# A change to a kernel

A Trainium2 kernel in Tile for eight cores. Each change is traced through the code before it is run; then its result is given, and at the end why.

## The inputs

From the reference program:

~~~python
D_MODEL = 1024
BATCH = 1
SEQ = 2048
DEPTH = 1
CHUNK = 64
QBLOCK = 128
EPS = 1e-6
D_MIX_A = D_MODEL
HGRN_EXPAND = 128
HGRN_HEADS = D_MIX_A // HGRN_EXPAND
HGRN_DK = HGRN_EXPAND
HGRN_DV = D_MIX_A // HGRN_HEADS
D_MIX_B = D_MODEL
SB_HEAD_DIM = 64
SB_HEADS = D_MIX_B // SB_HEAD_DIM
D_MIX = D_MIX_A + D_MIX_B
IN_WIDTHS = (HGRN_HEADS * HGRN_DK, HGRN_HEADS * HGRN_DK, D_MIX_A, D_MIX_A,
             D_MIX_B, D_MIX_B, D_MIX_B, D_MIX_B)
D_IN = sum(IN_WIDTHS)
IN_OFFSETS = tuple(int(v) for v in np.cumsum(IN_WIDTHS)[:-1])
kernel_name = "hybrid_hgrn2_stickbreaking_adaln_trunk"
_drawn_inputs = setup_float32
def setup_float32(seed: int = 0) -> dict:
    key = jax.random.key(0)
    ks = jax.random.split(key, 12)
    f32 = jnp.float32
    x = jax.random.normal(ks[0], (BATCH, SEQ, D_MODEL), f32)
    c = jax.random.normal(ks[1], (BATCH, D_MODEL), f32)
    w_ada = jax.random.normal(ks[2], (DEPTH, D_MODEL, 3 * D_MODEL), f32) * (0.5 * D_MODEL ** -0.5)
    b_ada = jax.random.normal(ks[3], (DEPTH, 3 * D_MODEL), f32) * 0.01
    norm_g = 1.0 + 0.01 * jax.random.normal(ks[4], (DEPTH, D_MODEL), f32)
    w_in = jax.random.normal(ks[5], (DEPTH, D_MODEL, D_IN), f32) * D_MODEL ** -0.5
    lb_logits = jax.random.normal(ks[6], (DEPTH, HGRN_HEADS * HGRN_DK), f32)
    hgrn_norm_g = 1.0 + 0.01 * jax.random.normal(ks[7], (DEPTH, HGRN_DV), f32)
    sb_norm_g = 1.0 + 0.01 * jax.random.normal(ks[8], (DEPTH, SB_HEAD_DIM), f32)
    w_out = jax.random.normal(ks[9], (DEPTH, D_MIX, D_MODEL), f32) * D_MIX ** -0.5
    final_g = 1.0 + 0.01 * jax.random.normal(ks[10], (D_MODEL,), f32)
    return {"x": x, "c": c, "w_ada": w_ada, "b_ada": b_ada, "norm_g": norm_g,
            "w_in": w_in, "lb_logits": lb_logits, "hgrn_norm_g": hgrn_norm_g,
            "sb_norm_g": sb_norm_g, "w_out": w_out, "final_g": final_g}
def setup_float32(seed=0):
    import zlib
    import numpy as np
    out = dict(_drawn_inputs(seed))
    spreads = {}
    factors = {'b_ada': 7.178, 'norm_g': 8.0, 'hgrn_norm_g': 8.0, 'sb_norm_g': 8.0, 'final_g': 5.845}
    for name, (base, spread) in spreads.items():
        noise = np.random.default_rng([zlib.crc32(name.encode()), seed]).standard_normal(out[name].shape)
        drawn = base * np.exp(spread * noise) if base else spread * noise
        out[name] = __import__('jax').numpy.asarray(drawn.astype(out[name].dtype))
    for name, factor in factors.items():
        out[name] = (out[name] * factor).astype(out[name].dtype)
    return out
def setup_inputs():
    return {k: jnp.asarray(v).astype(jnp.bfloat16) for k, v in setup_float32(0).items()}
~~~

## The kernel

This version passes the check below.

~~~python
import numpy as np
import ml_dtypes
from contextlib import ExitStack
import concourse.bass as bass
from concourse import mybir
F32 = mybir.dt.float32
BF = mybir.dt.bfloat16
FR = mybir.dt.float32r
U16 = mybir.dt.uint16
QDT = FR
A = mybir.ActivationFunctionType
O = mybir.AluOpType
EPS = 1e-6
D = 1024
S = 2048
GROUPS = [list(range(8))]
SLOT_BLOCK = [4, 5, 6, 2, 1, 0, 3, 7]
BQ, BK, BV, AI, AF, AQ, AG, BG = range(8)
ZMAX = 43.0
PRI = 40
LEVELS = [1, 2, 4, 8, 16, 32, 64]
def input_shard_spec():
    sh = ("core_a", "core_b", "hbm")
    return {"w_ada": (None, None, sh), "b_ada": (None, sh)}
def _constants():
    r = np.arange(128)
    ident = np.eye(128)
    tneg = -(r[:, None] >= r[None, :]).astype(np.float32)
    oneg = -np.ones((128, 128))
    mska = (r[None, :] >= r[:, None]).astype(np.float32)
    bneg = -30000.0 * np.eye(128)
    on128 = np.full((128, 128), 1.0 / 128)
    on64 = np.kron(np.eye(2), np.full((64, 64), 1.0 / 64))
    masks = [np.eye(128)]
    for h in LEVELS:
        n = r // (2 * h)
        right = (r // h) % 2
        m = (n[:, None] == n[None, :]) & (right[:, None] == 0) & (right[None, :] == 1)
        masks.append(m)
    pair = np.kron(np.ones((2, 2)), np.eye(64))
    return np.concatenate([ident, pair, tneg, oneg, mska, bneg, on128, on64] + masks, axis=1).astype(np.float32)
def kernel(tc, ins, outs):
    nc = tc.nc
    out = outs[0]
    x, w_in, w_out = ins["x"], ins["w_in"], ins["w_out"]
    pid = nc.sync.partition_id()
    consts_np = _constants().astype(ml_dtypes.bfloat16)
    nconst = consts_np.shape[1]
    cdram = nc.inline_tensor(np.ascontiguousarray(consts_np[:, 256:]), name="consts_tab")
    idram = nc.inline_tensor(np.ascontiguousarray(consts_np[:, :256]), name="ident_tab")
    with ExitStack() as es:
        cp = es.enter_context(tc.sbuf_pool(name="const", bufs=1))
        big = es.enter_context(tc.sbuf_pool(name="big", bufs=6))
        wk = es.enter_context(tc.sbuf_pool(name="work", bufs=2))
        sbp = es.enter_context(tc.sbuf_pool(name="sbp", bufs=4))
        pj = es.enter_context(tc.psum_pool(name="pj", bufs=2))
        pz = es.enter_context(tc.psum_pool(name="pz", bufs=5))
        po = es.enter_context(tc.psum_pool(name="po", bufs=1))
        nc.scalar.preload_act_table_set("natural_log_exp_and_others")
        craw = cp.tile([128, 8], BF, name="craw")
        nc.sync.dma_start(out=craw[:], in_=ins["c"][0, :].rearrange("(p k) -> p k", k=8))
        brow = cp.tile([1, 384], BF, name="brow")
        nc.scalar.dma_start(out=brow[:], in_=ins["b_ada"][0:1, :])
        wada = cp.tile([128, 8, 384], BF, name="wada", tag="fTw")
        nc.sync.dma_start(out=wada[:], in_=ins["w_ada"][0].rearrange("(p k) n -> p k n", k=8))
        xt = []
        for g in range(2):
            t = cp.tile([128, D], BF, name=f"xt{g}", tag=f"xt{g}")
            for u in range(2):
                nc.sync.dma_start(out=t[u * 64:(u + 1) * 64, :],
                                  in_=x[0, bass.ds(pid * 64 + (2 * g + u) * 512, 64), :])
            xt.append(t)
        cst = cp.tile([128, nconst], BF, name="cst")
        nc.scalar.dma_start(out=cst[:, 0:256], in_=idram[:, :])
        grow = cp.tile([16, 128], BF, name="grow")
        nc.scalar.dma_start(out=grow[0:8, :], in_=ins["norm_g"][0, :].rearrange("(k p) -> k p", p=128))
        nc.scalar.dma_start(out=grow[8:9, :], in_=ins["hgrn_norm_g"][0:1, :])
        nc.scalar.dma_start(out=grow[9:10, 0:64], in_=ins["sb_norm_g"][0:1, :])
        nc.scalar.dma_start(out=grow[9:10, 64:128], in_=ins["sb_norm_g"][0:1, :])
        nc.sync.dma_start(out=cst[:, 256:], in_=cdram[:, :])
        frow = cp.tile([1, D], BF, name="frow")
        nc.scalar.dma_start(out=frow[:], in_=ins["final_g"][:].unsqueeze(0))
        W = cp.tile([128, 8, 8, 128], BF, name="W")
        def load_w(s):
            nc.sync.dma_start(
                out=W[:, :, s, :],
                in_=w_in[0, :, bass.ds(pid * 128 + SLOT_BLOCK[s] * 1024, 128)].rearrange("(k p) n -> p k n", p=128),
            )
        def gate_w(s, src):
            nc.gpsimd.tensor_copy(out=W[0:1, 0, s, 0:1], in_=src)
            load_w(s)
        wo = {}
        def load_wo(a, rh, gate):
            t = big.tile([128, 4, D], BF, name=f"wo{a}{rh}", tag="big")
            if gate is not None:
                nc.gpsimd.tensor_copy(out=t[0:1, 0, 0:1], in_=gate)
            r0 = a * 1024 + rh * 512
            nc.sync.dma_start(out=t[:], in_=w_out[0, r0:r0 + 512, :].rearrange("(r p) n -> p r n", p=128))
            wo[a, rh] = t
        def C(i):
            return cst[:, i * 128:(i + 1) * 128]
        ident, pairc, tneg, oneg, mska, bneg, on128, on64 = [C(i) for i in range(8)]
        def bank(name="pjt"):
            return pj.tile([128, 512], F32, name=name, tag="pjt")
        epst = cp.tile([128, 1], F32, name="epst")
        nc.vector.memset(epst[:], EPS)
        one1 = cp.tile([1, 128], BF, name="one1")
        nc.vector.memset(one1[:], 1.0)
        def sigmoid_from_exp(sig, e):
            nc.scalar.activation(sig, e, A.Ln, bias=1.0)
            nc.scalar.activation(sig, sig, A.Exp, scale=-1.0)
        ee = cp.tile([128, 8], F32, name="ee")
        ec = cp.tile([128, 8], F32, name="ec")
        nc.vector.tensor_scalar(out=ee[:], in0=craw[:], scalar1=-ZMAX, scalar2=None, op0=O.max)
        nc.scalar.activation(ee[:], ee[:], A.Exp, scale=-1.0)
        sigmoid_from_exp(ec[:], ee[:])
        cact = cp.tile([128, 8], BF, name="cact")
        nc.vector.tensor_tensor(out=cact[:], in0=ec[:], in1=craw[:], op=O.mult)
        mp = bank("mp")
        for m in range(3):
            for k in range(8):
                nc.tensor.matmul(mp[:, m:m + 1], lhsT=wada[:, k, m * 128:(m + 1) * 128], rhs=cact[:, k:k + 1],
                                 start=(k == 0), stop=False)
            nc.tensor.matmul(mp[:, m:m + 1], lhsT=brow[0:1, m * 128:(m + 1) * 128], rhs=one1[0:1, 0:1],
                             start=False, stop=True)
        mine = cp.tile([128, 3], F32, name="mine")
        nc.vector.tensor_copy(mine[:], mp[:, 0:3])
        mod = cp.tile([128, 8, 3], F32, name="mod")
        modv = mod[:].rearrange("p r f -> p (r f)")
        hT = [big.tile([128, 8, 8, 64], BF, name=f"hT{t}", tag="big") for t in range(4)]
        XT = [[cp.tile([128, 2, 4, 64], BF, name=f"XT{g}{q}", tag=f"osend{2 * g + q}") for q in range(2)] for g in range(2)]
        identr = cp.tile([128, 128], FR, name="identr")
        nc.vector.tensor_copy(identr[:], ident)
        rcvs = [cp.tile([128, 8, 128], BF, name=f"rcv{t}") for t in range(3)]
        rcvs.append([cp.tile([128, 8, 64], BF, name=f"rcv3{a}") for a in range(2)])
        frs = [nc.dram_tensor(f"fr{t}", [1024, 512], BF) for t in range(2)]
        ces = ExitStack()
        cc = ces.enter_context(tc.collective(
            replica_groups=GROUPS, sems=14,
            shared_outs=[mod[:]] + [h[:] for h in hT] + [r[:] for r in rcvs[:3]]
            + [f[:, :] for f in frs]))
        sems = cc.sems
        cc.remote_dma_broadcast_einops(mod[:], mine[:], remote_sem=sems[0], repeat="R p f -> S p R f")
        cc.wait_inc(sems[0], 16, acquire=[mod[:]])
        for s_ in (BQ, BK):
            gate_w(s_, mine[0:1, 0:1])
        gps = bank("gps")
        nc.tensor.matmul(gps[:, 0:10], lhsT=grow[0:10, :], rhs=ident[0:10, 0:10], start=True, stop=True)
        gcol = cp.tile([128, 10], F32, name="gcol")
        nc.vector.tensor_copy(gcol[:], gps[:, 0:10])
        xns = []
        for g in range(2):
            junk = wk.tile([128, D], BF, name="junk", tag="junk", bufs=1)
            ss = wk.tile([128, 1], F32, name="ss")
            nc.scalar.activation(junk[:], xt[g][:], A.Square, accum_out=ss[:])
            nc.scalar.activation(ss[:], ss[:], A.Ln, bias=epst[:], scale=1.0 / D)
            nc.scalar.activation(ss[:], ss[:], A.Exp, scale=-0.5)
            xn = [sbp.tile([128, 512], FR, name="xn", tag=f"ac{g}{q}", bufs=1) for q in range(2)]
            for q in range(2):
                nc.vector.tensor_scalar(out=xn[q][:], in0=xt[g][:, q * 512:(q + 1) * 512], scalar1=ss[:],
                                        scalar2=None, op0=O.mult)
            xns.append(xn)
        s1 = cp.tile([128, 8], F32, name="s1")
        nc.vector.scalar_tensor_tensor(out=s1[:], in0=modv[:, 8:16], scalar=1.0, in1=gcol[:, 0:8],
                                       op0=O.add, op1=O.mult)
        for g in range(2):
            for q in range(2):
                tp = bank("tp")
                for kk in range(4):
                    nc.tensor.matmul(tp[:, kk * 128:(kk + 1) * 128], lhsT=xns[g][q][:, kk * 128:(kk + 1) * 128],
                                     rhs=identr[:], start=True, stop=True)
                for kk in range(4):
                    k = q * 4 + kk
                    dst = XT[g][q][:, :, kk, :]
                    src = tp[:, kk * 128:(kk + 1) * 128].rearrange("p (u t) -> p u t", u=2)
                    if q == 0:
                        nc.vector.tensor_scalar(out=dst, in0=src, scalar1=s1[:, k:k + 1], scalar2=modv[:, k:k + 1],
                                                op0=O.mult, op1=O.add)
                    else:
                        nc.scalar.activation(dst, src, A.Identity, bias=modv[:, k:k + 1], scale=s1[:, k:k + 1])
            for u in range(2):
                t = 2 * g + u
                for q in range(2):
                    cc.remote_dma_broadcast_einops(hT[t][:, :, 4 * q:4 * q + 4, :], XT[g][q][:, u, :, :],
                                                   remote_sem=sems[1 + 2 * t + q], repeat="R p k t -> S p R k t")
                for s_ in ((BV, AI), (BG, AF), (AQ, AG), ())[t]:
                    gate_w(s_, XT[g][1][0:1, u, 3, 63:64])
        for t in range(4):
            for q in range(2):
                cc.wait_inc(sems[1 + 2 * t + q], 16, acquire=[hT[t][:, :, 4 * q:4 * q + 4, :]])
        hg, sg = gcol[:, 8:9], gcol[:, 9:10]
        for g in range(2):
            xh = cp.tile([128, 2, 512], BF, name=f"xh{g}", tag=f"xt{g}")
            for u in range(2):
                for half in range(2):
                    nc.sync.dma_start(out=xh[half * 64:(half + 1) * 64, u, :],
                                      in_=x[0, bass.ds(pid * 64 + (2 * g + u) * 512, 64), half * 512:(half + 1) * 512])
            xt[g] = xh
        tnegr = cp.tile([128, 128], FR, name="tnegr")
        nc.vector.tensor_copy(tnegr[:], tneg)
        onegr = cp.tile([128, 128], FR, name="onegr")
        nc.vector.tensor_copy(onegr[:], oneg)
        pairf = cp.tile([128, 128], F32, name="pairf")
        nc.vector.tensor_copy(pairf[:], pairc)
        bqT = cp.tile([128, S], QDT, name="bqT")
        bkT = cp.tile([128, S], QDT, name="bkT")
        vi = cp.tile([128, 16, 256], BF, name="vi")
        fT = cp.tile([128, S], F32, name="fT", tag="fTw")
        kT = cp.tile([128, S], BF, name="kT")
        qT = cp.tile([128, S], BF, name="qT")
        gaT = cp.tile([128, S], BF, name="gaT")
        gbT = cp.tile([128, S], BF, name="gbT")
        def proj_T(slot, tg, evac, nrest=0):
            st = {}
            def part(k0):
                def f():
                    if k0 == 0:
                        st["ps"] = bank()
                    ps = st["ps"]
                    for k in range(k0, k0 + 4):
                        nc.tensor.matmul(ps[:].rearrange("p (r t) -> p r t", r=8), lhsT=W[:, k, slot, :],
                                         rhs=hT[tg][:, :, k, :], start=(k == 0), stop=(k == 7))
                    if k0 == 4:
                        st["rest"] = evac(ps)
                return f
            return [part(0), part(4)] + [lambda i=i: st["rest"][i]() for i in range(nrest)]
        def vi_unit(tg):
            st = {}
            def part(i):
                def f():
                    if i % 2 == 0:
                        st["ps"] = bank()
                    ps = st["ps"]
                    for k in range(8):
                        for u in range(2):
                            nc.tensor.matmul(ps[u * 64:(u + 1) * 64, (i % 2) * 256:(i % 2 + 1) * 256],
                                             lhsT=hT[tg][:, 2 * i + u, k, :],
                                             rhs=W[:, k, BV:AI + 1, :].rearrange("p a n -> p (a n)"),
                                             start=(k == 0), stop=(k == 7), skip_group_check=True)
                    if i % 2 == 1:
                        tb = tg * 4 + i - 1
                        nc.vector.tensor_copy(vi[:, tb:tb + 2, :], ps[:].rearrange("p (a n) -> p a n", a=2))
                return f
            return [part(i) for i in range(4)]
        def qkv(tg):
            sl = slice(tg * 512, (tg + 1) * 512)
            def evq(ps):
                nc.vector.tensor_scalar(out=bqT[:, sl], in0=ps[:], scalar1=0.125, scalar2=None, op0=O.mult)
            def evk(ps):
                nc.vector.tensor_copy(bkT[:, sl], ps[:])
            return proj_T(BQ, tg, evq) + proj_T(BK, tg, evk) + vi_unit(tg)
        def silu_proj(slot, tg, dst):
            sl = slice(tg * 512, (tg + 1) * 512)
            def ev(ps):
                xr = wk.tile([128, 512], BF, name="xr", bufs=2)
                nc.vector.tensor_scalar(out=xr[:], in0=ps[:], scalar1=-ZMAX, scalar2=None, op0=O.max)
                e = wk.tile([128, 512], BF, name="e_sig", bufs=2)
                def acts():
                    sig = wk.tile([128, 512], F32, name="sig", tag="f2k", bufs=3)
                    nc.scalar.activation(sig[:], xr[:], A.Exp, scale=-1.0)
                    nc.scalar.activation(sig[:], sig[:], A.Ln, bias=1.0)
                    nc.scalar.activation(e[:], sig[:], A.Exp, scale=-1.0)
                def mul():
                    nc.vector.tensor_tensor(out=dst[:, sl], in0=xr[:], in1=e[:], op=O.mult)
                return [acts, mul]
            return proj_T(slot, tg, ev, 2)
        def f_proj(tg):
            sl = slice(tg * 512, (tg + 1) * 512)
            def ev(ps):
                e = wk.tile([128, 512], F32, name="e_f", tag="f2k", bufs=3)
                nc.vector.tensor_scalar(out=e[:], in0=ps[:], scalar1=-ZMAX, scalar2=None, op0=O.max)
                def acts():
                    nc.scalar.activation(e[:], e[:], A.Exp, scale=-1.0)
                    sigmoid_from_exp(fT[:, sl], e[:])
                def mul():
                    nc.gpsimd.tensor_tensor(out=kT[:, sl], in0=fT[:, sl], in1=e[:], op=O.mult)
                return [acts, mul]
            return proj_T(AF, tg, ev, 2)
        def pipe(*units):
            n = max(2 * i + len(u) for i, u in enumerate(units))
            ticks = [[] for _ in range(n)]
            for i, u in enumerate(units):
                for k, f in enumerate(u):
                    ticks[2 * i + k].append(f)
            return [lambda fs=fs: [f() for f in fs] for fs in ticks]
        def bg(tg):
            return silu_proj(BG, tg, gbT)
        def aq(tg):
            return silu_proj(AQ, tg, qT)
        def ag(tg):
            return silu_proj(AG, tg, gaT)
        def gate_norm(ps, ones, gvec, gateT, tg, a, ftag):
            st = {}
            def square():
                sq = wk.tile([128, 512], BF, name="sq", tag="b1k" + ftag, bufs=1)
                nc.scalar.activation(sq[:], st["ob"][:], A.Square)
                st["sq"] = sq
            def mean():
                rs = bank("rs")
                nc.tensor.matmul(rs[:], lhsT=ones, rhs=st["sq"][:], start=True, stop=True)
                rstd = wk.tile([128, 512], F32, name="rstd", tag=ftag, bufs=2)
                nc.scalar.activation(rstd[:], rs[:], A.Ln, bias=epst[:])
                nc.scalar.activation(rstd[:], rstd[:], A.Exp, scale=-0.5)
                st["rstd"] = rstd
            def scale():
                on = wk.tile([128, 512], BF, name="on", tag="b1k" + ftag, bufs=1)
                nc.vector.scalar_tensor_tensor(out=on[:], in0=st["ob"][:], scalar=gvec, in1=st["rstd"][:], op0=O.mult,
                                               op1=O.mult)
                nc.vector.tensor_tensor(out=get_osend(tg, a)[:, :, 0:64] if tg == 3 else get_osend(tg, a)[:, :, a * 64:(a + 1) * 64],
                                        in0=on[:].rearrange("p (s t) -> p s t", s=8),
                                        in1=gateT[:, tg * 512:(tg + 1) * 512].rearrange("p (s t) -> p s t", s=8),
                                        op=O.mult)
            def copy():
                ob = wk.tile([128, 512], F32, name="ob", tag=ftag, bufs=2)
                nc.scalar.activation(ob[:], ps[:], A.Copy)
                st["ob"] = ob
            return [copy, square, mean, scale]
        osends = {}
        def get_osend(tg, a):
            key = (tg, a) if tg == 3 else tg
            if key not in osends:
                if tg == 3:
                    osends[key] = cp.tile([128, 8, 64], BF, name=f"os3{a}", tag=["osend3", "xnx"][a])
                else:
                    osends[key] = cp.tile([128, 8, 128], BF, name=f"os{tg}", tag=f"osend{tg}")
            return osends[key]
        class Pair:
            pass
        pairs = []
        for tg in range(4):
            for step in range(4 * tg + 4):
                p = Pair()
                p.tg, p.step, p.j = tg, step, 4 * tg + 3 - step
                p.off = max(0, p.j - 4 * tg) * 128
                p.diag = p.j >= 4 * tg
                pairs.append(p)
        att = {}
        def hp(h):
            return slice(h * 64, (h + 1) * 64)
        def st_qk(p):
            with tc.high_priority(offset=PRI):
                st_qk_(p)
        def st_qk_(p):
            if p.step == 0:
                a = [[sbp.tile([128, 512], FR, name=f"acc{h}{i}", tag=f"ac{h}{i}", bufs=1) for i in range(2)]
                     for h in range(2)]
                for h in range(2):
                    for i in range(2):
                        nc.gpsimd.memset(a[h][i][:].bitcast(F32), 0.0)
                att[p.tg] = a
            p.z = [pz.tile([128, 512], F32, name="z") for h in range(2)]
            for h in range(2):
                nc.tensor.matmul(p.z[h][:, p.off:], lhsT=bkT[hp(h), p.j * 128:(p.j + 1) * 128],
                                 rhs=bqT[hp(h), p.tg * 512 + p.off:(p.tg + 1) * 512], start=True, stop=True)
            if p.diag:
                for h in range(2):
                    nc.tensor.matmul(p.z[h][:, p.off:p.off + 128], lhsT=mska, rhs=bneg, start=False, stop=True,
                                     skip_group_check=True)
            for h in range(2):
                nc.vector.tensor_scalar(out=p.z[h][:, p.off:], in0=p.z[h][:, p.off:], scalar1=ZMAX, scalar2=None,
                                        op0=O.min)
        def st_sp(p, h):
            with tc.high_priority(offset=PRI):
                st_sp_(p, h)
        def st_sp_(p, h):
            if h == 0:
                p.sp = [None, None]
            sp = sbp.tile([128, 512], FR, name="sp")
            nc.scalar.activation(sp[:, p.off:], p.z[h][:, p.off:], A.Exp)
            nc.scalar.activation(sp[:, p.off:], sp[:, p.off:].bitcast(F32), A.Ln, bias=1.0)
            p.sp[h] = sp
        def st_acc(p, h):
            if p.j > 0:
                a0, a1 = att[p.tg][h][p.step % 2], att[p.tg][h][(p.step + 1) % 2]
                nc.gpsimd.tensor_tensor(out=a1[:, p.off:], in0=a0[:, p.off:].bitcast(F32),
                                        in1=p.sp[h][:, p.off:].bitcast(F32), op=O.add)
        def st_cum(p):
            with tc.high_priority(offset=PRI):
                st_cum_(p)
        def st_cum_(p):
            for h in range(2):
                nc.tensor.matmul(p.z[h][:, p.off:], lhsT=tnegr[:], rhs=p.sp[h][:, p.off:], start=False, stop=True,
                                 skip_group_check=True)
            coff = p.off + 128 if p.diag else 0
            if coff < 512:
                for h in range(2):
                    nc.tensor.matmul(p.z[h][:, coff:], lhsT=onegr[:], rhs=att[p.tg][h][p.step % 2][:, coff:],
                                     start=False, stop=True, skip_group_check=True)
        def st_w(p, h):
            with tc.high_priority(offset=PRI):
                st_w_(p, h)
        def st_w_(p, h):
            if h == 0:
                p.w = [None, None]
            w = sbp.tile([128, 512], BF, name="w")
            nc.scalar.activation(w[:, p.off:], p.z[h][:, p.off:], A.Exp)
            p.w[h] = w
        oTs = {}
        urgent = []
        def st_pv(p):
            with tc.high_priority(offset=PRI):
                st_pv_(p)
        def st_pv_(p):
            if p.step == 0:
                oTs[p.tg] = po.tile([128, 512], F32, name="oT")
            oT = oTs[p.tg]
            for h in range(2):
                nc.tensor.matmul(oT[hp(h), p.off:], lhsT=vi[:, p.j, h * 64:(h + 1) * 64], rhs=p.w[h][:, p.off:],
                                 start=(p.step == 0), stop=(p.j == 0), skip_group_check=True)
            if p.j == 0:
                urgent.extend(gate_norm(oT, on64, sg, gbT, p.tg, 1, "f2s"))
        Sf = cp.tile([128, 5, 128], F32, name="Sf")
        Sb = cp.tile([128, 16, 128], BF, name="Sb")
        def hgrn(tg):
            gs = slice(tg * 512, (tg + 1) * 512)
            pre = fT[:, gs]
            q, k = qT[:, gs], kT[:, gs]
            s = {}
            def score_mm(lhs, rhs):
                ps = bank("sc")
                for c in range(4):
                    cs = slice(c * 128, (c + 1) * 128)
                    nc.tensor.matmul(ps[:, cs], lhsT=lhs[:, cs], rhs=rhs[:, cs], start=True, stop=True)
                return ps
            def score_ev(lvl, ps):
                msk = C(8 + lvl)
                dst = s["A"][:].rearrange("p (c n) -> p c n", c=4)
                src = ps[:].rearrange("p (c n) -> p c n", c=4)
                if lvl == 0:
                    nc.vector.tensor_tensor(out=dst, in0=src, in1=msk.unsqueeze(1).to_broadcast([128, 4, 128]),
                                            op=O.mult)
                else:
                    nc.vector.copy_predicated(
                        out=dst, mask=msk.bitcast(U16).unsqueeze(1).to_broadcast([128, 4, 128]), data=src)
            def level(li):
                def f():
                    h = LEVELS[li]
                    def v(t):
                        return t.rearrange("p (n two h) -> p n two h", two=2, h=h)
                    if li == 0:
                        s["A"] = wk.tile([128, 512], BF, name="A", tag="hA", bufs=2)
                        s["suf"] = wk.tile([128, 512], F32, name="suf", tag="suf", bufs=1)
                        if tg == 0:
                            nc.gpsimd.memset(Sf[:, 4, :], 0.0)
                            nc.gpsimd.memset(Sb[:, 0, :], 0.0)
                        nc.gpsimd.memset(s["suf"][:], 1.0)
                        ps = score_mm(k, q)
                    else:
                        ps = score_mm(s["qk"][:], s["qk"][:])
                    suf = s["suf"]
                    tr = wk.tile([128, 256], F32, name="tr", bufs=1)
                    qk = wk.tile([128, 512], BF, name="qk")
                    s["qk"] = qk
                    nn = 512 // (2 * h)
                    tot_r = tr[:, 0:nn].unsqueeze(2).to_broadcast([128, nn, h])
                    tot_l = v(pre)[:, :, 0, h - 1:h].to_broadcast([128, nn, h])
                    nc.vector.tensor_copy(tr[:, 0:nn].unsqueeze(2), v(pre)[:, :, 1, h - 1:h])
                    if h == 1:
                        nc.gpsimd.tensor_copy(out=v(qk[:])[:, :, 0, :], in_=v(k)[:, :, 0, :])
                        nc.gpsimd.tensor_copy(out=v(suf[:])[:, :, 0, :], in_=tot_r)
                    else:
                        nc.vector.tensor_tensor(out=v(qk[:])[:, :, 0, :], in0=v(k)[:, :, 0, :],
                                                in1=v(suf[:])[:, :, 0, :], op=O.mult)
                        nc.gpsimd.tensor_tensor(out=v(suf[:])[:, :, 0, :], in0=v(suf[:])[:, :, 0, :], in1=tot_r,
                                                op=O.mult)
                    nc.vector.tensor_tensor(out=v(qk[:])[:, :, 1, :], in0=v(q)[:, :, 1, :], in1=v(pre)[:, :, 1, :],
                                            op=O.mult)
                    score_ev(li, ps)
                    nc.vector.tensor_tensor(out=v(pre)[:, :, 1, :], in0=v(pre)[:, :, 1, :], in1=tot_l, op=O.mult)
                return f
            def last():
                ps = score_mm(s["qk"][:], s["qk"][:])
                s["qd"] = wk.tile([128, 512], BF, name="qd", bufs=1)
                kd = wk.tile([128, 512], BF, name="kd", bufs=1)
                s["kd"] = kd
                nc.vector.tensor_tensor(out=kd[:], in0=k, in1=s["suf"][:], op=O.mult)
                nc.vector.tensor_tensor(out=s["qd"][:], in0=q, in1=pre, op=O.mult)
                score_ev(7, ps)
            def keys():
                kps = pj.tile([128, 1024], BF, name="kps", tag="pjt")
                for c in range(4):
                    nc.tensor.transpose(kps[:, c * 128:(c + 1) * 128], s["kd"][:, c * 128:(c + 1) * 128], ident)
                kds = wk.tile([128, 4, 128], BF, name="kds", bufs=1)
                s["kds"] = kds
                nc.vector.tensor_copy(kds[:].rearrange("p c n -> p (c n)"), kps[:, 0:512])
            def states():
                ds = bank("ds")
                for c in range(4):
                    nc.tensor.matmul(ds[:, c * 128:(c + 1) * 128], lhsT=s["kds"][:, c, :],
                                     rhs=vi[:, tg * 4 + c, 128:256], start=True, stop=True)
                for c in range(4):
                    ci = tg * 4 + c
                    if ci == 15:
                        break
                    nc.vector.scalar_tensor_tensor(out=Sf[:, c + 1, :], in0=Sf[:, c or 4, :],
                                                   scalar=pre[:, c * 128 + 127:c * 128 + 128],
                                                   in1=ds[:, c * 128:(c + 1) * 128], op0=O.mult, op1=O.add)
                nb = 3 if tg == 3 else 4
                nc.gpsimd.tensor_copy(out=Sb[:, tg * 4 + 1:tg * 4 + 1 + nb, :], in_=Sf[:, 1:1 + nb, :])
            def outs_():
                ops = bank("ops")
                for c in range(4):
                    ci = tg * 4 + c
                    cs = slice(c * 128, (c + 1) * 128)
                    nc.tensor.matmul(ops[:, cs], lhsT=vi[:, ci, 128:256], rhs=s["A"][:, cs], start=True, stop=False)
                    nc.tensor.matmul(ops[:, cs], lhsT=Sb[:, ci, :], rhs=s["qd"][:, cs], start=False, stop=True)
                s["gn"] = gate_norm(ops, on128, hg, gaT, tg, 0, "f2h")
                s["gn"][0]()
            return [level(i) for i in range(7)] + [last, keys, states, outs_] + [lambda i=i: s["gn"][i]() for i in range(1, 4)]
        gate_b = cp.tile([128, 512], F32, name="gate_b")
        fin_b = cp.tile([128, 512], BF, name="fin_b")
        def prep_out():
            ps = bank("gb")
            for half in range(2):
                for q in range(4):
                    kk = half * 4 + q
                    gl = wk.tile([128, 64], F32, name="gl")
                    nc.gpsimd.tensor_copy(out=gl[:], in_=modv[:, 16 + kk:17 + kk].to_broadcast([128, 64]))
                    nc.tensor.matmul(ps[half * 64:(half + 1) * 64, q * 128:(q + 1) * 128], lhsT=gl[:],
                                     rhs=identr[:].bitcast(F32), start=True, stop=True)
            nc.vector.tensor_copy(gate_b[:], ps[:])
            ps = bank("fb")
            for half in range(2):
                nc.tensor.matmul(ps[half * 64:(half + 1) * 64, :], lhsT=one1[0:1, 0:64],
                                 rhs=frow[0:1, half * 512:(half + 1) * 512], start=True, stop=True)
            nc.vector.tensor_copy(fin_b[:], ps[:])
        def outproj(tg):
            s = {}
            def send():
                while urgent:
                    urgent.pop(0)()
                cc.remote_dma_broadcast_einops(rcvs[tg][:], get_osend(tg, 0)[:], remote_sem=sems[9 + tg],
                                               rearrange="R p S x -> S p R x")
                cc.wait_inc(sems[9 + tg], 16, acquire=[rcvs[tg][:]], expected_ns=2500)
            def send_half(a):
                def f():
                    rcv = rcvs[3][a]
                    c2 = late["cc"]
                    c2.remote_dma_broadcast_einops(rcv[:], get_osend(3, a)[:], remote_sem=c2.sems[a],
                                                   rearrange="R p S x -> S p R x")
                    c2.wait_inc(c2.sems[a], 16, acquire=[rcv[:]], expected_ns=2000)
                return f
            def mm(i0, n=4):
                def f():
                    if i0 == 0:
                        s["ps"] = bank("y")
                    for i in range(i0, i0 + n):
                        if tg < 3:
                            R, a = i // 2, i % 2
                            lhs = rcvs[tg][:, R, a * 64:(a + 1) * 64]
                        else:
                            R, a = i % 8, i // 8
                            lhs = rcvs[3][a][:, R, :]
                        for half in range(2):
                            nc.tensor.matmul(s["ps"][half * 64:(half + 1) * 64, :], lhsT=lhs,
                                             rhs=wo[a, R // 4][:, R % 4, half * 512:(half + 1) * 512], start=(i == 0),
                                             stop=(i == 15), skip_group_check=True)
                return f
            def fin():
                r = wk.tile([128, 512], F32, name="r", bufs=1)
                nc.vector.tensor_tensor(out=r[:], in0=s["ps"][:], in1=gate_b[:], op=O.mult)
                nc.vector.tensor_tensor(out=r[:], in0=r[:], in1=xt[tg // 2][:, tg % 2, :], op=O.add)
                s["r"] = r
            def fin2():
                junk = wk.tile([128, 512], BF, name="junk2", tag="junk", bufs=1)
                ss = wk.tile([128, 1], F32, name="ss")
                nc.scalar.activation(junk[:], s["r"][:], A.Square, accum_out=ss[:])
                s["ss"] = ss
            def fin3():
                sp = bank("ssp")
                ss = s["ss"]
                nc.tensor.matmul(sp[:, 0:1], lhsT=pairf[:], rhs=ss[:], start=True, stop=True)
                rs = wk.tile([128, 1], F32, name="rs1")
                nc.scalar.activation(rs[:], sp[:, 0:1], A.Ln, bias=epst[:], scale=1.0 / D)
                nc.scalar.activation(rs[:], rs[:], A.Exp, scale=-0.5)
                s["rs"] = rs
            def fin4():
                rs = s["rs"]
                fo = cp.tile([128, 512], BF, name=f"fo{tg}", tag=f"fo{tg % 2}")
                nc.vector.scalar_tensor_tensor(out=fo[:], in0=s["r"][:], scalar=rs[:], in1=fin_b[:], op0=O.mult, op1=O.mult)
                s["fo"] = fo
            def gather():
                fr = frs[tg]
                cc.remote_dma_broadcast_einops(fr[:, :], s["fo"][:], remote_sem=sems[12 + tg],
                                               repeat="R p n -> S (R p) n")
                cc.wait_inc(sems[12 + tg], 16, acquire=[fr[:, :]])
                frv = fr[:, :].rearrange("(r h t) n -> h r t n", h=2, t=64)
                ov = out[0, tg * 512:(tg + 1) * 512, :].rearrange("(r t) n -> r t n", t=64)
                for half in range(2):
                    nc.sync.dma_start(out=ov[:, :, half * 512:(half + 1) * 512], in_=frv[half])
            def late_gather():
                c2 = late["cc"]
                dst = late["fin"][tg - 2]
                c2.remote_dma_broadcast_einops(dst[:], s["fo"][:], remote_sem=c2.sems[tg], repeat="R p n -> S p R n")
                c2.wait_inc(c2.sems[tg], 16, acquire=[dst[:]], expected_ns=2000)
                ov = out[0, tg * 512:(tg + 1) * 512, :].rearrange("(r t) n -> t r n", t=64)
                for half in range(2):
                    eng = nc.sync if half == 0 else nc.scalar
                    eng.dma_start(out=ov[:, :, half * 512:(half + 1) * 512],
                                  in_=dst[half * 64:(half + 1) * 64, :, :])
            if tg == 3:
                return [send_half(0)], [send_half(1), mm(0, 8), mm(8, 8), fin, fin2, fin3, fin4, late_gather]
            return [send], [mm(i) for i in (0, 4, 8, 12)] + [fin, fin2, fin3, fin4], [gather if tg < 2 else late_gather]
        late = {}
        def open_late():
            ces.close()
            late["fin"] = [big.tile([128, 8, 512], BF, name=f"fin{t}", tag="big") for t in (2, 3)]
            late["cc"] = ces.enter_context(tc.collective(
                replica_groups=GROUPS, sems=4,
                shared_outs=[t[:] for t in late["fin"]] + [r[:] for r in rcvs[3]]))
        def nop():
            pass
        def merge(a, b):
            res = []
            ia = ib = 0
            while ia < len(a) or ib < len(b):
                if ib >= len(b) or (ia < len(a) and ia * len(b) <= ib * len(a)):
                    res.append(a[ia])
                    ia += 1
                else:
                    res.append(b[ib])
                    ib += 1
            return res
        def wo_loads(items):
            def f():
                for a, rh, gate in items:
                    load_wo(a, rh, gate)
            return [f]
        for f in qkv(0):
            f()
        gate3 = hT[3][0:1, 0, 0, 0:1]
        h0, h1, h2, h3 = [hgrn(t) for t in range(4)]
        (sd0, op0, g0), (sd1, op1, g1), (sd2, op2, g2), (op3a, op3b) = [outproj(t) for t in range(4)]
        fill = [
            pipe(bg(0)) + qkv(1),
            wo_loads([(0, 0, gate3), (1, 0, gate3)]) + pipe(f_proj(0), aq(0), ag(0)) + merge(pipe(bg(1)) + qkv(2), h0)
            + [prep_out],
            pipe(f_proj(1), aq(1), ag(1)) + sd0 + wo_loads([(0, 1, None), (1, 1, None)])
            + merge(pipe(bg(2)) + qkv(3) + op0 + pipe(f_proj(2), aq(2)), h1),
            merge(pipe(f_proj(3), ag(2), aq(3)) + sd1 + [nop, nop] + g0 + pipe(bg(3), ag(3)) + op1, h2) + sd2
            + merge([nop] + g1 + [open_late, nop] + op2, h3) + g2 + op3a,
        ]
        n = len(pairs)
        cnt = [4, 8, 12, 16]
        pos = [0, 0, 0, 0]
        def pump(tg, k):
            if urgent:
                urgent.pop(0)()
            tgt = -(-len(fill[tg]) * k // (2 * cnt[tg] - 2))
            while pos[tg] < min(tgt, len(fill[tg])):
                fill[tg][pos[tg]]()
                pos[tg] += 1
        st_qk(pairs[0])
        st_qk(pairs[1])
        for h in range(2):
            st_sp(pairs[0], h)
            st_acc(pairs[0], h)
        for i, p in enumerate(pairs):
            nx = pairs[i + 1] if i + 1 < n else None
            st_cum(p)
            if nx:
                st_sp(nx, 0)
            st_w(p, 0)
            pump(p.tg, 2 * p.step + 2 if p.step >= cnt[p.tg] - 2 else 2 * p.step + 1)
            if i + 2 < n:
                st_qk(pairs[i + 2])
            if nx:
                st_acc(nx, 0)
                st_sp(nx, 1)
                st_acc(nx, 1)
            st_w(p, 1)
            pump(p.tg, 2 * p.step + 2)
            if i > 0:
                st_pv(pairs[i - 1])
        st_pv(pairs[-1])
        while urgent:
            urgent.pop(0)()
        for f in op3b:
            f()
        ces.close()
~~~

## The check

Each version is built for the chip and then run in the instruction-level simulator with its race detector on. The run must end, and the outputs must be finite and agree with the reference within bounds. A version can fail by a data race, a semaphore race, a deadlock, NaN or inf, wrong values, a read of memory that it has not written, or a refusal by the build. The simulator fills memory that was never written with NaN and refuses most reads of bytes that still belong to an earlier tile. Tile gives a tile its slot at its first write; tiles of one tag take their slots in the order in which the code first writes them, while other ready work may be reordered; a deadlock over slots is found when the kernel is built. The race detector takes semaphore waits and drains, with what follows from them, as order. Queue order serves between TensorE's matmuls and transposes, except in the row-tile case below; on another engine it does not order a compute instruction's write after an earlier compute instruction's read, whatever the distance. It also counts as data races, when nothing orders them, two engines on one PSUM bank and 32-partition quadrant, reads included; two matmuls from different row tiles of one tiling mode into one bank and quadrant; and two Pool instructions in which different Q7 cores both read or both write the same 16 partitions, the cores being counted from each operand's start partition. A wait on an engine's compute instruction covers its earlier compute instructions. Most reads of SBUF or PSUM bytes last written under another tensor's name are refused, padding included.

## Change 1, to the kernel above

~~~diff
--- before.py
+++ after.py
@@ -17,7 +17,7 @@
 SLOT_BLOCK = [4, 5, 6, 2, 1, 0, 3, 7]
 BQ, BK, BV, AI, AF, AQ, AG, BG = range(8)
 ZMAX = 43.0
-PRI = 40
+PRI = 100
 LEVELS = [1, 2, 4, 8, 16, 32, 64]
 def input_shard_spec():
     sh = ("core_a", "core_b", "hbm")
@@ -496,7 +496,7 @@
                                                    scalar=pre[:, c * 128 + 127:c * 128 + 128],
                                                    in1=ds[:, c * 128:(c + 1) * 128], op0=O.mult, op1=O.add)
                 nb = 3 if tg == 3 else 4
-                nc.gpsimd.tensor_copy(out=Sb[:, tg * 4 + 1:tg * 4 + 1 + nb, :], in_=Sf[:, 1:1 + nb, :])
+                nc.vector.tensor_copy(Sb[:, tg * 4 + 1:tg * 4 + 1 + nb, :], Sf[:, 1:1 + nb, :])
             def outs_():
                 ops = bank("ops")
                 for c in range(4):
@@ -633,12 +633,12 @@
         (sd0, op0, g0), (sd1, op1, g1), (sd2, op2, g2), (op3a, op3b) = [outproj(t) for t in range(4)]
         fill = [
             pipe(bg(0)) + qkv(1),
-            wo_loads([(0, 0, gate3), (1, 0, gate3)]) + pipe(f_proj(0), aq(0), ag(0)) + merge(pipe(bg(1)) + qkv(2), h0)
-            + [prep_out],
-            pipe(f_proj(1), aq(1), ag(1)) + sd0 + wo_loads([(0, 1, None), (1, 1, None)])
-            + merge(pipe(bg(2)) + qkv(3) + op0 + pipe(f_proj(2), aq(2)), h1),
-            merge(pipe(f_proj(3), ag(2), aq(3)) + sd1 + [nop, nop] + g0 + pipe(bg(3), ag(3)) + op1, h2) + sd2
-            + merge([nop] + g1 + [open_late, nop] + op2, h3) + g2 + op3a,
+            wo_loads([(0, 0, gate3), (1, 0, gate3)]) + pipe(f_proj(0), aq(0), ag(0))
+            + merge(pipe(bg(1)) + qkv(2) + pipe(f_proj(1), aq(1)), h0) + [prep_out],
+            [nop] * 4 + merge(pipe(ag(1), bg(2)) + sd0 + qkv(3) + pipe(f_proj(2), aq(2), ag(2)), h1)
+            + wo_loads([(0, 1, None), (1, 1, None)])
+            + merge(pipe(f_proj(3), aq(3)) + op0, h2),
+            [nop] * 2 + sd1 + sd2 + merge(pipe(bg(3), ag(3)) + g0 + op1, h3) + g1 + [open_late] + op3a + op2 + g2,
         ]
         n = len(pairs)
         cnt = [4, 8, 12, 16]
@@ -646,7 +646,7 @@
         def pump(tg, k):
             if urgent:
                 urgent.pop(0)()
-            tgt = -(-len(fill[tg]) * k // (2 * cnt[tg] - 2))
+            tgt = -(-len(fill[tg]) * k * 3 // (2 * (2 * cnt[tg] - 2)))
             while pos[tg] < min(tgt, len(fill[tg])):
                 fill[tg][pos[tg]]()
                 pos[tg] += 1
~~~

### Trace

1. The diff, hunk by hunk.
 - `PRI = 40` becomes 100: a scheduling offset on `st_qk`, `st_sp`, `st_cum`, `st_w` and `st_pv`.
 - The `Sb` copy in `states` moves from Pool to VectorE: `Sf` (F32, SBUF) to `Sb` (BF, SBUF).
 - The `fill` lists are reordered: projections, `hgrn` units, `wo` loads (tag `big`), sends (`sems[9..11]`), gathers (`sems[12..13]`), `open_late`.
 - `pump` runs 3/2 as fast: `tgt = ceil(len*k*3 / (2*(2*cnt-2)))`.

2. `PRI`. Does a larger offset change what is read or written? It moves ready work only. The tiles `z` (5 slots), `sp` and `w` are still first written in code order. The dependencies come from the access history, which does not contain the offset. No defect shows in these lines.

3. The `Sb` copy. The operands are `Sf[:, 1:1+nb, :]` and `Sb[:, tg*4+1 : tg*4+1+nb, :]`. For tg 0 they cover Sf 1..4 and Sb 1..4; for tg 3, nb = 3 gives Sf 1..3 and Sb 13..15. Both are in SBUF on 128 partitions, and VectorE casts F32 to BF on a copy. Sf 1..4 are written just above by `scalar_tensor_tensor`; for tg 3 the loop breaks at ci = 15, so slot 4 is not rewritten and not copied. The Trainium skill's page on VectorE warns that the pipeline flush does not make a same-engine read-after-write safe; here Tile places semaphores for tracked accesses. Legal and ordered.

4. `fill[0]` and `fill[1]`. For tg 0, cnt = 4, so the divisor is 12. At step 2 the call is `pump(0, 6)` and tgt = ceil(len*18/12), above len, so `qkv(1)` is issued before `st_qk(pairs[4])` at i = 2. In `fill[1]`, `f_proj(0)`, `aq(0)` and `ag(0)` come before h0. `f_proj(1)` and `aq(1)` now end in `fill[1]`, before h1 in `fill[2]`. h1's last unit needs `gaT` of group 1; `pipe(ag(1), bg(2))` opens the same merge, while the gate multiply is h1's last item. In order.

5. `fill[2]` and the `big` slots. hT0..hT3 hold four; wo00 and wo10 make six. wo01 and wo11 need two released slots. The last readers of hT0 are `f_proj(0)`, `aq(0)`, `ag(0)`; hT1's last is `ag(1)`, which precedes `wo_loads` in the code. `op0` reads `wo[a, 1]` after that load. The two `fin` tiles need hT2 and hT3: hT2's last readers are in `fill[2]`, and hT3's are `bg(3)` and `ag(3)`, before `open_late`. No cycle over `big`.

6. The `pjt` banks, two slots. `y` is held from `mm(0)` to `fin`, and the h unit merged with it takes and frees its bank within one function. A projection pipe starts its units two ticks apart, so one projection bank is held at a time, and it ends before `op0` or `op1` begins. At most two are live. Closed.

7. Sends. `send` reads the whole `get_osend(tg, 0)[:]`, that is [128, 8, 128]. Columns 0:64 of each slot come from `hgrn(tg)` (a = 0). Columns 64:128 come from the attention `gate_norm` (a = 1), which `st_pv_` queues with `if p.j == 0: urgent.extend(...)`. For sd0, group 0's last pair is pairs[3], whose `st_pv` is at i = 4, in group 1; sd0 runs in group 2. For sd1, group 1's last is pairs[11], with `st_pv` at i = 12, in group 2; sd1 runs in group 3. Both are complete.

8. For sd2: is group 2's attention half written before the send? Pair indices of group 2 are 12..23, and pairs[23] has step 11, j = 0. Its `st_pv` is the last line of iteration i = 24, the first pair of group 3.
 The length of `fill[3]`: 2 nops, sd1, sd2 make 4; `pipe(bg(3), ag(3))` 6, g0 1 and `op1` 7 make 14; h3 is 11 + 3 = 14, so the merge is 28; g1, `open_late`, op3a, `op2` (7), g2 make 11. Total 43. The divisor is 2*(2*16-2) = 60.
 At i = 24, step 0: `pump(3, 1)` gives ceil(129/60) = 3, so nop, nop, sd1 are issued. Then `pump(3, 2)` gives ceil(258/60) = 5, so index 3, sd2, is issued with index 4. Only after that does `if i > 0: st_pv(pairs[i - 1])` run pairs[23].

9. Does the drain `while urgent: urgent.pop(0)()` inside `send` close it? `urgent` receives the four group 2 functions only in that later `st_pv`. At sd2 it cannot hold them. Anything left from group 1 is long gone: four items, popped or drained in group 2. So the send traces a read of os2 whose columns 64:128 have no writer earlier in the code.

10. Could the tile dependency delay the read? Dependencies follow the traced order: the later write `get_osend(2, 1)[:, :, 64:128]` becomes a write after the send's read, not a source of it. The os2 tile itself exists, since h2's gate multiply in `fill[2]` wrote its columns 0:64 (all of `fill[2]` is issued by its end).

11. What lies in those bytes? os2 has tag `osend2`, 2048 bytes per partition, `bufs=1`. The earlier tile of that tag is XT[1][0], [128, 2, 4, 64] BF = 1024 bytes. So columns 64:128 of slots 0..3 still hold bytes written under XT10, and those of slots 4..7 were never written. The send reads both kinds, on every schedule. No memset or copy covers them.

12. The rest of `fill[3]`. g1 stands before `open_late` and uses the old `cc`; op3a follows `open_late` and h3; g2 uses `late`. These stay in order. They come after the fault.

13. Weighing. The only fault found is sd2, placed two nops and one send into group 3, two pumps before the attention half of os2 is produced. It is certain, and met at the send, before any wrong product reaches an output. Wrong values or NaN would be later consequences of the same read. The forecast is a refused read of bytes that os2 never wrote.

Verdict before the run: it reads memory that it has not written, or goes out of bounds (chance of passing: 3 in 100).

### Result

The version read memory that it had not written, or went out of bounds.

~~~text
concourse.bass_interp.WorkerFailure: Worker process crashed during simulation: 8 (exit code 1)
Worker 8 raised RuntimeError: Attempt to read data for sbuf tensor os2_1971 (id: 285) accessed memory that's potentially conflicting with
- XT10_190 (line 131, id: 28)
~~~

## Why change 1 failed

Another version passed the same check. Against the failing version:

~~~diff
--- before.py
+++ after.py
@@ -646,6 +646,8 @@
         def pump(tg, k):
             if urgent:
                 urgent.pop(0)()
+            if k <= 2 and tg > 0:
+                return
             tgt = -(-len(fill[tg]) * k * 3 // (2 * (2 * cnt[tg] - 2)))
             while pos[tg] < min(tgt, len(fill[tg])):
                 fill[tg][pos[tg]]()
~~~

`sd2` stands at index 3 of the new `fill[3]`, behind two `nop`s and `sd1`. The list has 45 entries: 4, a merge of 15 and 14, then 12. At the first pair of group 3, `pump(3, 1)` aims at ceil(135/60) = 3 and `pump(3, 2)` at ceil(270/60) = 5, so `sd2` is issued there. Only at the end of that iteration does `st_pv(pairs[i - 1])` run the pair with `p.j == 0` of group 2 and extend `urgent`. The drain `while urgent:` in `send` therefore finds nothing of group 2, and `get_osend(tg, 0)[:]` is read whole with columns 64:128 unwritten. Tile orders by code order, so the later write cannot serve that read. Tag `osend2` held XT10: 1024 of the 2048 bytes, slots 0 to 3; the message names exactly os2 and XT10.

In the passing kernel `sd2` follows the whole merge with `h2`, well after that `st_pv`.

The repair, `if k <= 2 and tg > 0:` with `return`, skips both pumps of that pair. The next, `pump(3, 3)`, aims at ceil(405/60) = 7; `urgent` now holds group 2's four functions: the pump pops the first, and the `send` of `sd1` drains the other three before `sd2`. That cures the order.

A chip would be harmed (not run): the code sends stale bytes in place of the attention half, and `op2` multiplies them.

The trace in hindsight. Step 8 decided it, with steps 9 to 11 supplying the empty drain, the code-order dependency and the leftover XT bytes. Its list count is false: "`op1` 7" should be 8 (four `mm`, four `fin` functions), likewise "`op2` (7)"; so 14 is 15, "the merge is 28" is 29, 11 is 12 and "Total 43" is 45. The targets stay 3 and 5. Step 13's "two pumps before the attention half of os2 is produced" is false: `scale` is the fourth function queued after `sd2`, popped at the fourth later pump. The result settles that the read is refused for XT10's leftover bytes. No step rested on left-out lines.

To carry over. When fill work is moved to the head of a group or pumped faster, compute at which pump each send is issued and compare it with the `st_pv` that queues the last writer of the sent tile. A drain of a queue protects nothing if the queue is filled later in the same iteration.
